# A change to a kernel

A Trainium2 kernel in Tile. Each change is traced through the code before it is run; then its result is given, and at the end why.

## The inputs

From the reference program:

~~~python
D_MODEL = 1024
BATCH = 1
SEQ = 1024
DEPTH = 1
HEAD_DIM = 64
N_FOX_HEADS = 8
N_SB_HEADS = 8
FOX_WIDTH = N_FOX_HEADS * HEAD_DIM
SB_WIDTH = N_SB_HEADS * HEAD_DIM
MIX_WIDTH = FOX_WIDTH + SB_WIDTH
IN_COLS = 3 * FOX_WIDTH + 3 * SB_WIDTH + N_FOX_HEADS
Q_BLOCK = 128
N_MEM = 256
N_MEM_HEADS = 4
MEM_HEAD_DIM = D_MODEL // N_MEM_HEADS
D_FF = ((8 * D_MODEL // 3 + 255) // 256) * 256
CONV_WIDTH = 3
EPS = 1e-6
kernel_name = "hybrid_fox_stickbreak_memxattn_convffn"
_drawn_inputs = setup_inputs
def setup_inputs(seed: int = 0) -> dict:
    key = jax.random.key(seed)
    ks = jax.random.split(key, 24)
    f32 = jnp.float32
    def nrm(k, shape, fan_in):
        return jax.random.normal(k, shape, f32) * (fan_in ** -0.5)
    def gain(k, shape):
        return 1.0 + 0.02 * jax.random.normal(k, shape, f32)
    return {
        "x": jax.random.normal(ks[0], (BATCH, SEQ, D_MODEL), f32),
        "mem": jax.random.normal(ks[1], (BATCH, N_MEM, D_MODEL), f32),
        "attn_norm_g": gain(ks[2], (DEPTH, D_MODEL)),
        "w_in": nrm(ks[3], (DEPTH, D_MODEL, IN_COLS), D_MODEL),
        "b_forget": jnp.linspace(1.0, 6.0, N_FOX_HEADS, dtype=f32)[None, :]
                    + 0.1 * jax.random.normal(ks[4], (DEPTH, N_FOX_HEADS), f32),
        "fox_out_g": gain(ks[5], (DEPTH, FOX_WIDTH)),
        "sb_out_g": gain(ks[6], (DEPTH, SB_WIDTH)),
        "w_out": nrm(ks[7], (DEPTH, MIX_WIDTH, D_MODEL), MIX_WIDTH),
        "xattn_norm_g": gain(ks[8], (DEPTH, D_MODEL)),
        "mem_norm_g": gain(ks[9], (DEPTH, D_MODEL)),
        "w_mq": nrm(ks[10], (DEPTH, D_MODEL, D_MODEL), D_MODEL),
        "w_mkv": nrm(ks[11], (DEPTH, D_MODEL, 2 * D_MODEL), D_MODEL),
        "w_mo": nrm(ks[12], (DEPTH, D_MODEL, D_MODEL), D_MODEL),
        "ffn_norm_g": gain(ks[13], (DEPTH, D_MODEL)),
        "w_up": nrm(ks[14], (DEPTH, D_MODEL, 2 * D_FF), D_MODEL),
        "conv_w": nrm(ks[15], (DEPTH, CONV_WIDTH, 2 * D_FF), CONV_WIDTH),
        "conv_b": 0.02 * jax.random.normal(ks[16], (DEPTH, 2 * D_FF), f32),
        "w_down": nrm(ks[17], (DEPTH, D_FF, D_MODEL), D_FF),
        "final_norm_g": gain(ks[18], (D_MODEL,)),
    }
def setup_inputs(seed=0):
    import zlib
    import numpy as np
    out = dict(_drawn_inputs(seed))
    spreads = {}
    factors = {'attn_norm_g': 2.669,
     'fox_out_g': 5.226,
     'sb_out_g': 5.088,
     'xattn_norm_g': 8.0,
     'mem_norm_g': 8.0,
     'ffn_norm_g': 4.772,
     'conv_b': 4.984,
     'final_norm_g': 2.903}
    for name, (base, spread) in spreads.items():
        noise = np.random.default_rng([zlib.crc32(name.encode()), seed]).standard_normal(out[name].shape)
        drawn = base * np.exp(spread * noise) if base else spread * noise
        out[name] = __import__('jax').numpy.asarray(drawn.astype(out[name].dtype))
    for name, factor in factors.items():
        out[name] = (out[name] * factor).astype(out[name].dtype)
    return out
~~~

## The kernel

This version passes the check below. Parts that the changes do not touch are left out, as marked.

~~~python
from bisect import insort
from contextlib import ExitStack
from heapq import heappop, heappush
import concourse.bass as bass
import concourse.tile as tile
from concourse import mybir
from concourse._compat import with_exitstack
from concourse.masks import make_identity
F32 = mybir.dt.float32
F32R = mybir.dt.float32r
BF16 = mybir.dt.bfloat16
AF = mybir.ActivationFunctionType
# ... lines 13 to 16 left out
P = 128
D = 1024
KC = D // P
S = 1024
TB = S // P
# ... lines 22 to 28 left out
C_ATTN = 0
C_OUTG = 8
C_XATTN = 16
C_MEM = 24
C_FFN = 32
C_CW = 40
C_CB = C_CW + 3 * 2 * NFB
NPCOL = C_CB + 2 * NFB
class Step:
    def __init__(self, eng, length, f, after, take, give, at, late, lock, behind, seq):
        self.eng, self.length, self.f, self.after = eng, length, f, after
# ... lines 40 to 47 stand in the diff
                 len(self.steps))
        self.steps.append(s)
        return s
    def change(self, names, by):
        for n in names:
            self.bufs[n] += by
    def emit(self, upto=None):
        for s in self.steps[self.emitted:upto]:
            s.f()
            self.change(s.take, -1)
            self.change(s.give, 1)
            s.begin = s.end = 0.0
        self.emitted = len(self.steps) if upto is None else upto
    def run(self):
        left = self.steps[self.emitted:]
        due = {e: [] for e in ("PE", "ACT", "DVE", "POOL", "DMA")}
        free, locked = dict.fromkeys(due, 0.0), dict.fromkeys(due, 0.0)
        followers, missing, order, ending = {}, {}, [], []
        for s in left:
            fore = [p for p in s.after if p.end is None]
            missing[s.seq] = len(fore)
            for p in fore:
                followers.setdefault(p.seq, []).append(s)
            if not fore:
                insort(due[s.eng], (s.at, s.seq, 0.0, s))
        now, events = 0.0, [0.0]
        while len(order) < len(left):
            while ending and ending[0][0] <= now:
                self.change(heappop(ending)[2].give, 1)
            began = False
            for eng, q in due.items():
                if free[eng] > now:
                    continue
# ... lines 81 to 86 stand in the diff
                    slow = s.lock and other and locked[other] > now
                    del q[n]
                    s.begin = now
                    s.end = free[eng] = now + s.length * ((1.6 if eng == "DVE" else 1.3) if slow else 1.0)
                    if s.lock:
                        locked[eng] = s.end
                    self.change(s.take, -1)
                    heappush(ending, (s.end, s.seq, s))
                    heappush(events, s.end)
                    heappush(events, s.end + s.late)
# ... lines 97 to 103 stand in the diff
            if began:
                continue
            while events and events[0] <= now:
                heappop(events)
            assert events, "the steps wait for each other"
            now = events[0]
        return [s.f for s in order]
@with_exitstack
def hybrid_block(ctx, tc, x, mem, w, wf, pcol, bfg, fing, out):
    nc = tc.nc
    V, A, G, T = nc.vector, nc.scalar, nc.gpsimd, nc.tensor
    const = ctx.enter_context(tc.tile_pool(name="const", bufs=1))
    small = ctx.enter_context(tc.tile_pool(name="small", bufs=4))
    dram = ctx.enter_context(tc.tile_pool(name="dram", bufs=1, space=DRAM))
    x1_d = dram.tile([S, D], F32, name="x1_d")
    x2_d = dram.tile([S, D], F32, name="x2_d")
    a_d = [dram.tile([P, S], F32, name=f"a_d{n}") for n in range(NFB)]
# ... lines 121 to 139 left out
        V.tensor_scalar(out=dst[:, :n], in0=ss[:, :n], scalar1=1.0 / cnt, scalar2=EPS,
                        op0=ALU.mult, op1=ALU.add)
# ... lines 142 to 147 left out
    def make_w(rp, wp):
        def get(i, eng=G):
            hi = wp.tile([P, 1024], F32R, tag="whi", name=f"whi{i}")
            lo = wp.tile([P, 1024], F32R, tag="wlo", name=f"wlo{i}")
            for c in (slice(0, 512), slice(512, 1024)):
                raw = rp.tile([P, 512], F32, tag="wraw", name=f"wraw{i}", bufs=3)
# ... lines 154 to 163 left out
        T.matmul(o, lt[0], rt[0], start=start, stop=False)
        T.matmul(o, lt[0], rt[1], start=False, stop=False)
        T.matmul(o, lt[1], rt[0], start=False, stop=stop)
# ... lines 167 to 171 left out
        V.scalar_tensor_tensor(out=lo, in0=ps, scalar=scale, in1=hi.bitcast(F32),
                               op0=ALU.mult, op1=ALU.subtract)
    def norm_half(src_tiles, gcol, hi, lo, pst, wk, n=4, tags=(("T", 2),), xtag="xn", eng=V):
        ss = small.tile([P, 4], F32, tag="ss", bufs=2, name="ss")
        rs = small.tile([P, 4], F32, tag="rs", bufs=2, name="rs")
        xn = []
        for j in range(n):
            xs = src_tiles[j]
            t = wk.tile([P, D], F32, tag=xtag, name="xn")
# ... lines 181 to 187 left out
        for kc in range(KC):
            tg, nb = tags[kc % len(tags)]
# ... lines 190 to 194 left out
    wp = ctx.enter_context(tc.tile_pool(name="wp", bufs=2, reuse_waits="tile"))
# ... lines 196 to 199 left out
    V.memset(pad.tile([P, 56], F32, name="pad"), 0.0)
    tb_ = ctx.enter_context(tc.tile_pool(name="tb", bufs=1, side="right", reuse_waits="tile"))
    sqp = ctx.enter_context(tc.tile_pool(name="sqp", bufs=1, reuse_waits="tile"))
    slot_pool.update({0: ta, 3: ta, 1: tb_, 2: tb_})
    def slot(k, nm, kc=KC, dt=F32R):
        t = slot_pool[k].tile([P, 4096], dt, tag=f"t{k}", name=nm)
        return t.rearrange("p (k c) -> p k c", k=kc)
    qkp = {"f": ctx.enter_context(tc.tile_pool(name="qkf", bufs=2, reuse_waits="tile"))}
    vp = ctx.enter_context(tc.tile_pool(name="vp", bufs=3, reuse_waits="tile"))
    def slot_list(k, nm, kc=KC):
# ... lines 210 to 223 left out
    ps = att.enter_context(tc.tile_pool(name="ps", bufs=2, space=PSUM, reuse_waits="tile"))
    first_w = []
    hT = [half(0, 1, "h1_0"), half(2, 3, "h1_1")]
    with tc.tile_pool(name="nx", bufs=4, side="right", reuse_waits="tile") as nx:
# ... lines 228 to 254 left out
        G.affine_select(out=mask_f, in_=zb, compare_op=ALU.is_ge, fill=NEG, base=0,
                        pattern=[[-1, P]], channel_multiplier=1)
        G.affine_select(out=mask_s, in_=zb, compare_op=ALU.is_ge, fill=NEG, base=-1,
                        pattern=[[-1, P]], channel_multiplier=1)
    qkp["s"] = att.enter_context(tc.tile_pool(name="qks", bufs=2, reuse_waits="tile"))
    pp = att.enter_context(tc.tile_pool(name="pp", bufs=1, reuse_waits="tile"))
    sw = att.enter_context(tc.tile_pool(name="sw", bufs=2, reuse_waits="tile"))
# ... lines 262 to 267 left out
        V.tensor_tensor(wfl, wfr, wfh.bitcast(F32), op=ALU.subtract)
# ... lines 269 to 272 left out
            pf = ps.tile([P, 512], F32, tag="P", name="pf")
# ... lines 274 to 278 left out
        A.activation(fe, fe, AF.Exp, scale=-1.0)
        A.activation(fe, fe, AF.Ln, bias=1.0)
        V.tensor_scalar(out=fz, in0=fz, scalar1=-1.0, scalar2=0.0, op0=ALU.mult, op1=ALU.max)
        V.tensor_tensor_scan(out=fc, data0=fz, data1=fe, initial=0.0, op0=ALU.add, op1=ALU.add)
        nc.sync.dma_start(negc_d, fc)
    NT = 4
    R_STEP, T_OFF, T_LEN, W_LEAD, E_LEAD = 0.28, 0.698, 0.655, 1.688, 0.101
    plan = Plan({"P": 2, "S": 3, "T": 2, "O": 1, "th": NT, "tl": NT, "aw": 2, "ost": 2, "fx": 4, "raw": 3,
                 "hi": 0, "lo": 0, "negc": 2, "v": 3} | {f"p{i}": 1 for i in range(TB)})
    PE, ACT, DVE, POOL, DMA = "PE", "ACT", "DVE", "POOL", "DMA"
# ... lines 289 to 295 left out
    def prep(i, at):
        t = weights[i] = {}
        out_ = []
        for n, c in enumerate((slice(0, 512), slice(512, 1024))):
            def load(n=n, c=c):
                t["raw", n] = wp.tile([P, 512], F32, tag="wraw", name=f"wraw{i}", bufs=3)
                in_turn("load", lambda: nc.sync.dma_start(t["raw", n], w[i, :, c]))
            def high(n=n, c=c):
                if n == 0:
                    t["hi"] = wp.tile([P, 1024], F32R, tag="whi", name=f"whi{i}")
                A.activation(t["hi"][:, c], t["raw", n], AF.Copy)
            def low(n=n, c=c):
                if n == 0:
                    t["lo"] = wp.tile([P, 1024], F32R, tag="wlo", name=f"wlo{i}")
# ... lines 310 to 312 left out
            l_ = plan.add(DMA, 100, load, [], ["raw"], at=at, late=2600, behind=b_[0][0])
            h_ = plan.add(ACT, act(512), high, [l_], ["hi"] * (n == 0), at=at, behind=b_[0][1])
            o_ = plan.add(DVE, dve(512), low, [h_], ["lo"] * (n == 0), ["raw"], at=at, lock=True, behind=b_[0][2])
# ... lines 316 to 321 left out
    line = []
    def proj_v(pr, wi, pace, ready=None):
# ... lines 324 to 326 left out
                pvs[tb] = ps.tile([P, 512], F32, tag="P", name="pv")
# ... lines 328 to 343 left out
        h_ = []
        for tbs in ((0, 1), (2,), (3,), (4,), (5,), (6, 7)):
            for k in range(2):
                for tb in tbs:
# ... lines 348 to 353 left out
                    if k == 1:
                        x_ = plan.add(ACT, 2 * act(128), lambda tb=tb: high(tb), [line[-1]] + h_,
                                      ["v", "v"] * (tb == 0), at=at - E_LEAD)
                        h_ = [x_]
                        vdone[pr, tb] = plan.add(DVE, 2 * dve(128), lambda tb=tb: low(tb), [x_], [], ["P"], at=at - E_LEAD)
    def proj_qk(kind, pr, wi, pace, ready):
        nm, k2 = f"{kind}{pr}", k2s[kind]
        t_ = qks[kind, pr] = {}
        r = [slice(0, HD), slice(HD, P)]
        def products(which, th, kc):
            if kc == 0:
                t_["pq"] = ps.tile([P, 512], F32, tag="P", name="pq")
# ... lines 366 to 369 left out
        def high(which, th):
            c, pq = slice(th * 512, (th + 1) * 512), t_["pq", which, th]
            if th == 0:
                tg = "k1" if which else "q"
                t_[tg] = [qkp[kind].tile([P, S], F32R, tag=tg, name=f"{tg}{nm}{a}") for a in range(2)]
# ... lines 375 to 389 left out
        for which in range(2):
            for th in range(2):
# ... lines 392 to 398 left out
                h_ = plan.add(ACT, (2 + 2 * which) * act(512), lambda which=which, th=th: high(which, th), [line[-1]] + rows,
# ... lines 400 to 402 left out
    def proj_mem(wi, pace, ready):
        cell = {}
# ... lines 405 to 411 left out
        def keys(c, kc0):
            mT = cell["mT"]
            if kc0 == 0:
                cell["pk", c] = ps.tile([P, 512], F32, tag="P", name="pk")
# ... lines 416 to 419 left out
        def vals(nh, kc, mb):
            mT = cell["mT"]
            if kc == 0 and mb == 0:
# ... lines 423 to 425 left out
                cell["pv", nh] = [ps.tile([P, 512], F32, tag="P", name="pmv") for _ in range(2)]
# ... lines 427 to 429 left out
        def hi_lo(o, src, n, at):
            h_ = plan.add(ACT, act(n), lambda: A.activation(o()[0], src(), AF.Copy), [line[-1]], at=at - E_LEAD)
# ... lines 432 to 451 left out
    negcs, kindend, before, stored, rms = {}, [], [None], {}, []
    class Group:
        def __init__(self, kind, pr, a, g, m):
            self.kind, self.pr, self.a, self.g, self.m = kind, pr, a, g, m
            self.rows, self.sp = {}, {}
# ... lines 457 to 544 left out
        def values(self):
# ... lines 546 to 548 left out
            for kb in range(nkb):
# ... lines 550 to 554 left out
                h_ = [plan.add(ACT, act(n), lambda kb=kb, n=n: self.high(kb, n), t_ + h_, ["th"], at=at)]
                l_ = [plan.add(DVE, dve(n), lambda kb=kb, n=n: self.low(kb, n), h_ + l_, ["tl"], ["T"], at=at)]
                o_ = [plan.add(PE, 2 * mm(n), lambda kb=kb, n=n: self.apply(kb, n), l_ + o_ + [vdone[pr, kb]],
# ... lines 558 to 571 left out
            if pr > 0:
                q_ = plan.add(POOL if pr < 3 else DVE, 1280 if pr < 3 else dve(512), self.end7, [q_], [], ["ost"], at=at,
                              lock=True)
# ... lines 575 to 590 left out
        def apply(self, kb, n):
            if kb == 0:
                self.po = ps.tile([P, 512], F32, tag="O", name="po", bufs=1)
# ... lines 594 to 649 left out
        for kc in range(n):
# ... lines 651 to 671 left out
        at = spot[0] - 1 + spot[1] / (share[spot[0]] * 1e3)
# ... lines 673 to 775 left out
        for tb in range(TB):
            pm = ps.tile([P, 512], F32, tag="P", name="pm")
# ... lines 778 to 783 left out
    x1p = ctx.enter_context(tc.tile_pool(name="x1p", bufs=1, reuse_waits="tile"))
    xr = [x1p.tile([P, D], F32, tag=f"xr{tb}", name=f"xr{tb}") for tb in range(TB)]
    mid = ExitStack()
    wk = mid.enter_context(tc.tile_pool(name="wk", bufs=7, reuse_waits="tile"))
    ps = mid.enter_context(tc.tile_pool(name="ps2", bufs=3, space=PSUM, reuse_waits="tile"))
    wrk = mid.enter_context(tc.tile_pool(name="wrk", bufs=1, reuse_waits="tile"))
    waiting = []
    def evac_second(tb, nsl, pm):
        if nsl.start == 0:
# ... lines 793 to 799 left out
            for t, p_ in waiting:
# ... lines 801 to 804 left out
        V.scalar_tensor_tensor(out=xr[tb][:, nsl], in0=pm, scalar=rsg[1][:, tb:tb + 1], in1=xr[tb][:, nsl],
                               op0=ALU.mult, op1=ALU.add)
# ... lines 807 to 822 left out
                pq = ps.tile([P, 512], F32, tag="P", name="pqm", bufs=3)
# ... lines 824 to 827 left out
            p = wk.tile([P, D], F32, tag="xn", name="pm").rearrange("p (j m) -> p j m", j=4)
# ... lines 829 to 831 left out
                st = ps.tile([P, 512], F32, tag="S", name="stm", bufs=3)
# ... lines 833 to 856 left out
        pt = ps.tile([P, 512], F32, tag="T", name="ptm", bufs=2)
# ... lines 858 to 860 left out
    def head_values(c, hl):
        po = ps.tile([P, 512], F32, tag="P", name="pom", bufs=3)
        for mb in range(2):
            mm3(po, (mv[0][:, mb, c * P:(c + 1) * P], mv[1][:, mb, c * P:(c + 1) * P]), hl[mb], mb == 0, mb == 1)
        return po
    add, sub = ALU.add, ALU.subtract
    lo_, hi_ = slice(0, 512), slice(512, 1024)
    ngain = wrk.tile([P, 4], F32, name="ngain")
    V.tensor_scalar(out=ngain, in0=pc[:, C_FFN + 4:C_FFN + 8], scalar1=-1.0, scalar2=None, op0=ALU.mult)
    probs = mem_probs(0)
    omw = [slot(k, f"om0{n_}").rearrange("p k c -> p (k c)") for k, n_ in ((3, "h"), (0, "l"))]
    om = [[t[:, c * 512:(c + 1) * 512] for c in range(KC)] for t in omw]
    for h in range(4):
        hl = []
        for mb in range(2):
            pt = turn_probs(h, mb)
            hl.append(value_tiles(mb))
            split(*hl[mb], pt, 1.0)
        for c in (2 * h, 2 * h + 1):
            split(om[0][c], om[1][c], head_values(c, hl), -1.0)
# ... lines 881 to 887 stand in the diff
        return [t[:, h_] for t in ts for h_ in (lo_, hi_)]
    def pairs(t):
        return t[:, :512], t[:, 512:]
    def onto_a(dst, src):
        nc.gpsimd.dma_start(dst, src, accum_op=add)
    s1t, a22t = [[qkp["f"].tile([P, D], F32, tag=g, name=f"om1{g}{i}") for i in range(2)] for g in ("q", "k1")]
    s3t, s4t, u = [vp.tile([P, 2, 1024], F32, tag="v", name=f"mos{i}") for i in range(3)]
    s3t, s4t, u = [[t[:, i, :] for i in range(2)] for t in (s3t, s4t, u)]
    s1, a22, s3, a22n12, u = two(s1t), two(a22t), two(s3t), two(s4t), two(u)
    def om_pair(a, q, i):
        return omw[a][:, (4 * q + 2 * i) * 512:(4 * q + 2 * i + 2) * 512].bitcast(F32)
    def values_steps():
        cell, evs, chain_ = {}, [], []
        for h in range(4):
            need = []
            for mb in range(2):
                def turn(h=h, mb=mb):
                    cell["pt", mb] = turn_probs(h, mb)
                def high(h=h, mb=mb):
                    cell["hl", h, mb] = value_tiles(mb)
# ... lines 908 to 914 stand in the diff
                need += [h_, l_]
# ... lines 916 to 942 stand in the diff
        for n, c in enumerate((lo_, hi_)):
            def load(n=n, c=c):
                wmo[i, "raw", n] = wp.tile([P, 512], F32, tag="wraw", name=f"wraw{to + i}", bufs=3)
                nc.sync.dma_start(wmo[i, "raw", n], w[to + i, :, c])
            def high(n=n, c=c):
                if n == 0:
                    wmo[i] = [wp.tile([P, 1024], F32R, tag="whi", name=f"whi{to + i}")]
                A.activation(wmo[i][0][:, c], wmo[i, "raw", n], AF.Copy)
            def low(n=n, c=c):
                if n == 0:
# ... lines 953 to 959 stand in the diff
            wmo_steps.append([l_, h_, o_])
            out_ += [h_, o_]
        return out_
    ready_mo, pmos, chain_ = [[], []] + [weight_steps(i) for i in (2, 3)], {}, []
    u_steps, lo_steps = [], []
    for s in range(2):
        for j in range(4):
            for k in range(2):
                def prod(s=s, j=j, k=k):
                    if k == 0:
                        pmos[s, j] = ps.tile([P, 512], F32, tag="S", name="pmo", bufs=3)
                    wt = [wmo[2 * s + k][a].rearrange("p (k c) -> p k c", k=2) for a in range(2)]
                    for f in (2 * k, 2 * k + 1):
# ... lines 973 to 979 stand in the diff
                A.activation(u[j], pmos[0, j], AF.Copy, scale=-1.0)
            def evac_lo(s=s, j=j):
                V.tensor_tensor(xr[j][:, lo_], xr[j][:, lo_], pmos[s, j], op=sub)
            after = chain_
# ... lines 984 to 1003 stand in the diff
        banks_, chain_ = {}, []
        for f in range(4):
            o = {}
            pool, tg = (wk, ("xn", "xn")) if f % 2 else (wp, ("whi", "wlo"))
            take = ("xn", "xn") if f % 2 else ("hi", "lo")
            need = []
            at = at0 + 2.8 * f
            for m, (v, n_) in enumerate(((va, na), (vb, nb))):
                def high(m=m, v=v, f=f, o=o, pool=pool, tg=tg):
                    o[m] = pairs(pool.tile([P, 1024], F32R, tag=tg[m], name="mo" + "ab"[m]))
                    A.activation(o[m][0], v[f], AF.Copy)
                def low(m=m, v=v, f=f, o=o):
                    V.tensor_tensor(o[m][1], v[f], o[m][0].bitcast(F32), op=sub)
                h_ = on(ACT, ROUND, high, n_[f], [take[m]], at=at - 2)
                l_ = on(DVE, LOW, low, [h_], at=at - 2, lock=True)
                split_steps.setdefault((k, m), []).append(l_)
                need += [h_, l_]
            for j in range(4):
                def prod(f=f, j=j, o=o):
                    if f == 0:
                        banks_[j] = ps.tile([P, 512], F32, tag=tags[j], name="mo", bufs=2 if tags[j] == "T" else 3)
                    c = slice(j * P, (j + 1) * P)
                    mm3(banks_[j], (o[0][0][:, c], o[0][1][:, c]), o[1], f == 0, f == 3)
                chain_ = [on(PE, MM, prod, chain_ + need, [tags[j]] * (f == 0), list(take) * (j == 3), at=at + 0.7 * j)]
                if f == 3:
                    split_steps.setdefault((k, "out"), []).append(chain_[0])
        return banks_
    def each(steps, n):
        return [[steps[f // n]] for f in range(4)]
    finals = {j: [] for j in range(TB)}
    def outs(k, j, tag, *parts_, after=()):
        last = [split_steps[k, "out"][j], *after]
        for n, (rows, f_) in enumerate(parts_):
            last = [on(DVE, LOW, f_, last, [], [tag] * (n == len(parts_) - 1), at=outs_at)]
            for r_ in rows:
                finals[r_].append(last[0])
# ... lines 1040 to 1077 stand in the diff
    def retile(k, nm, dt=F32):
        return x1p.tile([P, D], dt, tag=f"xr{k}", name=nm)
    tiles = {}
    def lazy(name, make):
        if name not in tiles:
            tiles[name] = make()
        return tiles[name]
    def b_views(q):
        return lazy(("b", q), lambda: views(slot((3, 0)[q], ("b11", "b21")[q]).rearrange("p k c -> p (k c)"), 8))
    ssr = [[small.tile([P, 4], F32, tag=g, bufs=2, name=g) for g in ("ss", "rs")] for _ in range(2)]
    xns, spills = {}, {}
    def norm_steps(th, at):
        out_ = []
        ss, rs = ssr[th]
        for j in range(4):
            row = 4 * th + j
            def square(j=j, row=row):
                xns[th, j] = wk.tile([P, D], F32, tag="xn", name="xn")
                A.activation(xns[th, j], xr[row], AF.Square, accum_out=ss[:, j:j + 1])
            def mean(j=j):
                V.tensor_scalar(out=rs[:, j:j + 1], in0=ss[:, j:j + 1], scalar1=1.0 / D, scalar2=EPS,
                                op0=ALU.mult, op1=ALU.add)
            def power(j=j):
                G.tensor_tensor(rs[:, j:j + 1], rs[:, j:j + 1], mhalf[:, :1], op=ALU.pow)
            def scale(j=j, row=row):
                V.tensor_scalar(out=xns[th, j], in0=xr[row], scalar1=rs[:, j:j + 1], scalar2=None, op0=ALU.mult)
            q_ = on(ACT, 1060, square, finals[row], ["xn"], at=at + j)
            q_ = on(DVE, 150, mean, [q_], at=at + j)
            q_ = on(POOL, 550, power, [q_], at=at + j - 3)
            out_.append(on(DVE, 760, scale, [q_], at=at + j))
            spills[row] = on(DMA, 100, lambda row=row: nc.sync.dma_start(x2_d[row * P:(row + 1) * P, :], xr[row]),
                             finals[row], at=at + j, late=3500)
        return out_
    def tr(th, kc):
        pt = ps.tile([P, 512], F32, tag="T", name="ptn", bufs=2)
# ... lines 1113 to 1119 stand in the diff
        def turn(kc=kc, cell=cell):
            cell["pt"] = tr(0, kc)
        def plain(kc=kc, cell=cell):
            f1[kc] = views(lazy(("f1", kc // 2), lambda: retile(kc // 2, f"f1{kc // 2}")), 2)[kc % 2]
            A.activation(f1[kc], cell["pt"], AF.Identity, scale=col(C_FFN + kc))
        def high(kc=kc, cell=cell):
            A.activation(b_views(kc // 4)[kc % 4], cell["pt"], AF.Identity, scale=col(C_FFN + kc))
        def low(kc=kc, cell=cell):
# ... lines 1128 to 1136 stand in the diff
        b_steps[kc] = [h_, l_]
    ops = [{}, {}]
    tmp = []
    def op_tile(e, o):
        def make():
            if o in ("a11", "a12"):
                return pairs(wp.tile([P, 1024], F32R, tag="whi" if o == "a11" else "wlo", name=f"{o}{e}"))
            if e == 0 and o != "s4":
                t = lazy("ops0", lambda: slot(1, "ops").rearrange("p k c -> p (k c)"))
                i = ("s1", "s2", "s3", "a22").index(o)
                return pairs(t[:, i * 1024:(i + 1) * 1024])
            if e == 1 and o == "s3":
                return pairs(sqp.tile([P, 1024], F32R, tag="sq", name="s31"))
            if e == 1 and o == "s4":
                return tuple(wrk.tile([P, 512], F32R, tag=g, name="s4" + g) for g in ("pth1", "ptl1"))
            return pairs(wk.tile([P, 1024], F32R, tag="xn", name=f"{o}{e}"))
# ... lines 1153 to 1166 left out
        eng.tensor_tensor(dst, a, b, op=op)
# ... lines 1168 to 1174 left out
        V.tensor_tensor(dst[1], src, dst[0].bitcast(F32), op=sub)
# ... lines 1176 to 1179 left out
    def prep_sums(n):
        o = ops[n % 2]
        r11, r12, r21, r22 = raws[n]
        m1, m2 = tmp[:2]
        G.tensor_tensor(m1, r21, r22, op=add)
        split_op(o["s1"], m1, A)
        G.tensor_tensor(m2, r11, m1, op=sub)
        split_op(o["s2"], m2, A)
        G.tensor_tensor(r21, r21, r11, op=sub)
        split_op(o["s3"], r21, A)
        G.tensor_tensor(r12, r12, m2, op=add)
# ... lines 1191 to 1200 left out
        for kc in range(4):
# ... lines 1202 to 1216 left out
                wraws[n, 1] = views(wk.tile([P, D], F32, tag="xn", name="raw_v1"), 2)
# ... lines 1218 to 1221 left out
    def high_low(n, o, src, after, at, eng, take=()):
# ... lines 1223 to 1227 left out
        h_ = on(eng, ROUND if eng == ACT else 640, high, after, take, at=at, lock=eng == POOL)
        l_ = on(DVE, LOW, lambda: V.tensor_tensor(ops[n][o][1], src(), ops[n][o][0].bitcast(F32), op=sub), [h_],
# ... lines 1230 to 1232 left out
    def gate_steps(n, g_, after, at):
        for k, o in enumerate(("a11", "a12")):
            high_low(n, o, lambda k=k: wraws[n, 0][k], [g_] + after, at + k, POOL, [("hi", "lo")[k]])
    def sum_steps(n, g_, v_, at, free, take):
        def total(dst, a, b, op, after, at):
            return [on(POOL, SUM, lambda: G.tensor_tensor(dst(), a(), b(), op=op), after, at=at, lock=True)]
# ... lines 1239 to 1241 left out
            return lambda: wraws[n, a][k]
        x_ = total(m, r_(1, 0), r_(1, 1), add, [g_, v_] + free.get("m", []), at)
        a_ = high_low(n, "s1", m, x_ + free["s1"], at, ACT, take.get("s1", ()))
        x_ = total(m, r_(0, 0), m, sub, a_, at + 1)
        high_low(n, "s2", m, x_ + free["s2"], at + 1, ACT, take.get("s2", ()))
        z_ = total(r_(0, 1), r_(0, 1), m, add, op_steps[n, "a12"] + x_, at + 2)
        high_low(n, "s4", r_(0, 1), z_ + free["s4"], at + 2, ACT, take.get("s4", ()))
        y_ = total(r_(1, 0), r_(1, 0), r_(0, 0), sub, x_, at + 3)
        high_low(n, "s3", r_(1, 0), y_ + free["s3"], at + 3, ACT, take.get("s3", ()))
        high_low(n, "a22", r_(1, 1), [v_] + free["a22"], at + 4, POOL, take.get("a22", ()))
    mo_raw = [q_ for l_ in wmo_steps for q_ in l_]
    g0, v0 = load_steps(0, ([evs[7]], [evs[7]]), (["m0"], ["m1"]), (60, 61))
    tmps = on(DMA, 0, lambda: tmp.extend(wp.tile([P, 512], F32, tag="wraw", name=f"tmp{i}", bufs=3) for i in range(3)),
              mo_raw, ["raw"] * 3, at=60, late=0)
    gate_steps(0, g0, [split_steps[4, m][0] for m in range(2)], 80)
    free = split_steps[6, 1] + t4s
    sum_steps(0, g0, v0, 86, {"m": [tmps], "s1": free, "s2": free, "s3": free, "a22": free, "s4": []}, {"s4": ["xn"]})
    norm1 = norm_steps(1, 85)
    t_steps = {}
    def rest(i):
        if "rest" not in tiles:
            t = [qkp["f"].tile([P, 1024], F32R, tag=g, name=f"bt_{g}", bufs=b) for g, b in
                 (("q", 2), ("q", 2), ("k1", 2), ("k1", 2), ("k20", 1))]
            t = sum([views(t_, 2) for t_ in t], [])
            for n in range(3):
                t += views(vp.tile([P, 2, 1024], F32R, tag="v", name=f"bt_v{n}").rearrange("p k c -> p (k c)"), 4)
            tiles["rest"] = t
        return tiles["rest"][i]
    def t_view(q, i):
        if q == "t1":
# ... lines 1272 to 1276 left out
        n = ("b22", "t3", "t4").index(q) * 8 + i
        return rest(n) if n < 22 else lazy("t4x", lambda: views(wk.tile([P, D], F32R, tag="xn", name="t4x"), 2))[n - 22]
    def t_plain(q, k):
        if q == "t1":
            return views(lazy(("t1", k // 2), lambda: retile(4 + k // 2, f"t1f{k // 2}")), 2)[k % 2]
        return views(lazy(("t2", k // 2), lambda: retile(6, "t2f0") if k < 2 else
                          wk.tile([P, D], F32, tag="xn", name="t2f1")), 2)[k % 2]
    def t_split(q, k, src, after, at, take=()):
        def high():
            A.activation(t_view(q, k), src(), AF.Copy)
        def low():
            V.tensor_tensor(t_view(q, 4 + k), src(), t_view(q, k).bitcast(F32), op=sub)
# ... lines 1289 to 1295 stand in the diff
        def first_t(k=k):
            V.scalar_tensor_tensor(out=t_plain("t1", k), in0=pts[k], scalar=col(C_FFN + k), in1=f1[k],
                                   op0=ALU.mult, op1=sub)
        x_ = on(PE, 436, turn, norm1, ["T"], at=82 + k)
        t_steps["t1f", k] = on(DVE, 650, first_t, [x_, f_steps[k], spills[4 + k // 2]], [], ["T"], at=88 + k)
        t_split("t1", k, lambda k=k: t_plain("t1", k), [t_steps["t1f", k], evs[7]], 89 + k)
    for k in range(4):
        def turn(k=k):
            pts[4 + k] = tr(1, 4 + k)
        def second_t(k=k):
            V.scalar_tensor_tensor(out=t_plain("t2", k), in0=pts[4 + k], scalar=ngain[:, k:k + 1], in1=t_plain("t1", k),
                                   op0=ALU.mult, op1=add)
        def high(k=k):
            A.activation(t_view("b22", k), pts[4 + k], AF.Identity, scale=col(C_FFN + 4 + k))
        def low(k=k):
            V.scalar_tensor_tensor(out=t_view("b22", 4 + k), in0=pts[4 + k], scalar=col(C_FFN + 4 + k),
                                   in1=t_view("b22", k).bitcast(F32), op0=ALU.mult, op1=sub)
        x_ = last_turn = on(PE, 436, turn, norm1, ["T"], ["xn"] * 4 * (k == 3), at=86 + k)
        y_ = on(DVE, 650, second_t, [x_, t_steps["t1f", k], spills[6]], ["xn"] * (k == 2), at=92 + k)
        h_ = on(ACT, 45 + ROUND, high, [x_] + kept, at=92 + k)
        t_steps["b22", k] = [h_, on(DVE, 650, low, [h_, y_], [], ["T"], at=92.5 + k)]
        t_steps["t2f", k] = y_
        t_split("t2", k, lambda k=k: t_plain("t2", k), [y_] + split_steps[4, 1] + split_steps[3, 1], 93 + k)
        if k % 2:
            for q in range(2):
                def onto_f1(q=q, i=k // 2):
                    onto_a(tiles["f1", 2 * q + i], tiles["t2", i])
                accs["t", q, k // 2] = on(POOL, STORE, onto_f1, [t_steps["t2f", k - 1], y_] + [f_steps[4 * q + k - 1], f_steps[4 * q + k]],
                                          at=93 + k - 10, late=ADD)
    for q in range(2):
        for k in range(4):
            t_split(("t3", "t4")[q], k, lambda q=q, k=k: f1[4 * q + k], [accs["t", q, k // 2]] + kept, 101 + 3 * q + k / 2,
                    ["xn"] * (q == 1 and k == 2))
    on(DMA, 0, lambda: None, [accs["t", q, 1] for q in range(2)] + t_steps["t2", 2] + t_steps["t2", 3], [], ["xn"], at=90, late=0)
    g1, v1 = load_steps(1, ([tmps], [last_turn]), ([], ["xn"]), (66, 90))
    gate_steps(1, g1, [split_steps[4, m][2] for m in range(2)], 87)
    done0 = [q_ for o in ("s1", "s2", "s3", "s4", "a11", "a12", "a22") for q_ in op_steps[0, o]]
    sum_steps(1, g1, v1, 108, {"m": done0, "s1": [], "s2": [], "s3": done0, "s4": done0, "a22": []},
              {o: ["xn"] for o in ("s1", "s2", "a22")})
    def part_steps(n, k, op, q, tag, need, at):
        c_ = []
        for kc in range(4):
            def f_(kc=kc):
                v_ = b_views(("b11", "b21").index(q)) if q in ("b11", "b21") else {i: t_view(q, i) for i in (kc, 4 + kc)}
                part(n, k, op, v_, tag, kc)
            c_ = [on(PE, MM, f_, c_ + need[kc] + op_steps[n, op], [tag] * (kc == 0), at=at + 0.7 * kc)]
        return c_[0]
    cgs = [None, None]
    for n in range(2):
        x_ = [part_steps(n, "p1", "a11", "b11", "P", [b_steps[kc] for kc in range(4)], 85 + 5.6 * n),
              part_steps(n, "p2", "a12", "b21", "S", [b_steps[4 + kc] for kc in range(4)], 88 + 5.6 * n)]
        def copy(n=n):
            cgs[n] = retile(7, "cg1") if n else wk.tile([P, D], F32, tag="xn", name="cg0")
            A.activation(cgs[n][:, hi_], banks[n, "p1"], AF.Copy)
        def total(n=n):
            V.tensor_tensor(cgs[n][:, lo_], banks[n, "p2"], cgs[n][:, hi_], op=add)
        y_ = on(ACT, ROUND, copy, x_[:1] + ([spills[7], norm1[3]] if n else []), ["xn"] * (n == 0), ["P"], at=92 + 6 * n)
        on(DVE, LOW, total, [y_, x_[1]], [], ["S"], at=95 + 6 * n)
    for k, op, q, tag, at in (("p5", "s1", "t1", "P", 96), ("p6", "s2", "t2", "S", 99), ("p3", "s4", "b22", "T", 102),
                              ("p7", "s3", "t3", "P", 105), ("p4", "a22", "t4", "S", 108)):
# ... lines 1356 to 1360 left out
    b11, b21 = b_views(0), b_views(1)
    t1, t2, b22, t3, t4 = [[t_view(q, i) for i in range(8)] for q in ("t1", "t2", "b22", "t3", "t4")]
    cv, yg, yv = [retile(4 + i, nm) for i, nm in enumerate(("cv", "yg", "yv"))]
    def conv(y, c, cb):
        A.activation(y, c, AF.Identity, scale=col(C_CW + 2 * 2 * NFB + cb), bias=col(C_CB + cb))
        V.scalar_tensor_tensor(out=y[:, 1:], in0=c[:, :1023], scalar=col(C_CW + 2 * NFB + cb),
                               in1=y[:, 1:], op0=ALU.mult, op1=ALU.add)
        V.scalar_tensor_tensor(out=y[:, 2:], in0=c[:, :1022], scalar=col(C_CW + cb),
                               in1=y[:, 2:], op0=ALU.mult, op1=ALU.add)
# ... lines 1370 to 1403 left out
        V.scalar_tensor_tensor(out=yv[:, lo_], in0=yg[:, lo_], scalar=-1.0, in1=yv[:, lo_],
                               op0=ALU.mult, op1=ALU.mult)
# ... lines 1406 to 1420 left out
    lo_, hi_ = slice(0, 512), slice(512, 1024)
# ... lines 1422 to 1454 left out
    def dn_product(fa, fb, held=0, done=None):
        nonlocal step
        o = four()
        kept = []
# ... lines 1459 to 1484 left out
        A.activation(r1[j], o[j], AF.Copy, scale=-1.0)
# ... lines 1486 to 1506 left out
        V.tensor_tensor(ru[j], o[j], r1[j], op=add)
        for t, t_ in ((r7, ru), (ru, r5), (r5, r7)):
# ... lines 1509 to 1511 left out
        V.tensor_tensor(ru[j], ru[j], o[j], op=sub)
# ... lines 1513 to 1528 left out
        V.tensor_scalar(out=ss[:, 0:1], in0=ss[:, 0:1], scalar1=ss[:, 1:2], scalar2=None, op0=add)
        rsqrt_mean(rs, ss, 1, D)
        V.scalar_tensor_tensor(out=t, in0=t, scalar=rs[:, 0:1], in1=gb, op0=ALU.mult, op1=ALU.mult)
# ... lines 1532 to 1607 left out
~~~

## The check

Each version is built for the chip and then run in the instruction-level simulator with its race detector on. The run must end, and the outputs must be finite and agree with the reference within bounds. A version can fail by a data race, a semaphore race, a deadlock, NaN or inf, wrong values, a read of memory that it has not written, or a refusal by the build. The simulator fills memory that was never written with NaN and refuses most reads of bytes that still belong to an earlier tile. Tile gives a tile its slot at its first write; tiles of one tag take their slots in the order in which the code first writes them, while other ready work may be reordered; a deadlock over slots is found when the kernel is built.

## Change 1, to the kernel above

~~~diff
--- before.py
+++ after.py
@@ -40,8 +40,8 @@
         self.take, self.give, self.at, self.late, self.lock, self.behind, self.seq = take, give, at, late, lock, behind, seq
         self.begin = self.end = None
 class Plan:
-    def __init__(self, bufs):
-        self.bufs, self.steps, self.emitted = dict(bufs), [], 0
+    def __init__(self, bufs, ahead=None):
+        self.bufs, self.steps, self.emitted, self.ahead = dict(bufs), [], 0, ahead
     def add(self, eng, length, f, after=(), take=(), give=(), at=0.0, late=200, lock=False,
             behind=None):
         s = Step(eng, length, f, list(after), list(take), list(give), at, late, lock, behind,
@@ -81,6 +81,9 @@
                 for n, (_, _, ready, s) in enumerate(q):
                     if ready > now or s.behind is not None and s.behind.begin is None:
                         continue
+                    if self.ahead is not None and now < (s.at - self.ahead) * 1e3:
+                        heappush(events, (s.at - self.ahead) * 1e3)
+                        continue
                     if any(self.bufs[b] < s.take.count(b) for b in s.take):
                         continue
                     other = {"DVE": "POOL", "POOL": "DVE"}.get(eng)
@@ -97,7 +100,7 @@
                     for f in followers.get(s.seq, ()):
                         missing[f.seq] -= 1
                         if not missing[f.seq]:
-                            insort(due[f.eng], (f.at, f.seq, max(p.end + p.late for p in f.after), f))
+                            insort(due[f.eng], (f.at, f.seq, max(p.end + p.late * (p.eng != f.eng) for p in f.after), f))
                     order.append(s)
                     began = True
                     break
@@ -881,7 +884,8 @@
     probs = mem_probs(1)
     to = ti0 + 8
     wmo = {i: getw(to + i) for i in range(2)}
-    mid_plan = Plan({"P": 3, "S": 3, "T": 2, "hi": 0, "lo": 0, "raw": 3, "xn": 3, "m0": 1, "m1": 1})
+    AHEAD = 12
+    mid_plan = Plan({"P": 3, "S": 3, "T": 2, "hi": 0, "lo": 0, "raw": 3, "xn": 3, "m0": 1, "m1": 1}, AHEAD)
     on = mid_plan.add
     MM, ROUND, LOW, SUM, STORE, ADD = 3 * 232, act(512), dve(512), 1300, 1050, 6000
     def two(ts):
@@ -908,7 +912,7 @@
                     A.activation(cell["hl", h, mb][0], cell["pt", mb], AF.Copy)
                 def low(h=h, mb=mb):
                     V.tensor_tensor(cell["hl", h, mb][1], cell["pt", mb], cell["hl", h, mb][0].bitcast(F32), op=sub)
-                at = 6.5 * h + 0.5 * mb - 3
+                at = 4 * h + 0.5 * mb
                 chain_ = [on(PE, 436, turn, chain_, ["T"], ["xn"] * mb, at=at, late=200)]
                 h_ = on(ACT, ROUND, high, chain_, [f"m{mb}"], at=at)
                 l_ = on(DVE, LOW, low, [h_], [], ["T"], at=at)
@@ -916,27 +920,34 @@
             for cc in range(2):
                 def prod(c=2 * h + cc, h=h):
                     cell["po", c] = head_values(c, [cell["hl", h, mb] for mb in range(2)])
-                def evac(c=2 * h + cc):
-                    for t in ((s3, s1), (a22, a22n12))[c // 4]:
-                        A.activation(t[c % 4], cell["po", c], AF.Copy)
+                c = 2 * h + cc
+                f, q = c % 4, c // 4
                 p_ = on(PE, 2 * MM, prod, need, ["P"], ["m0", "m1"] * cc, at=at)
-                evs.append(on(ACT, 2 * ROUND, evac, [p_], [], ["P"], at=at))
+                def plain(c=c, t=(s1, a22)[q][f]):
+                    A.activation(t, cell["po", c], AF.Copy)
+                def plus_high(c=c, t=(s3, a22n12)[q][f]):
+                    V.tensor_tensor(t, cell["po", c], om[0][c].bitcast(F32), op=add)
+                def plus_low(c=c, t=(s3, a22n12)[q][f]):
+                    V.tensor_tensor(t, t, om[1][c].bitcast(F32), op=add)
+                def onto_s1(c=c, t=s1[f]):
+                    V.tensor_tensor(t, cell["po", c], t, op=add)
+                a_ = [on(ACT, ROUND, plain, [p_], at=at)]
+                if q == 1:
+                    a_ += [on(DVE, LOW, onto_s1, [p_, made["s1", 0, f]], at=at)]
+                h_ = on(DVE, LOW, plus_high, [p_] + a_, [], ["P"], at=at)
+                made[("s1", "a22")[q], 0, f] = a_[0]
+                made["s1", q, f] = a_[-1]
+                made[("s3", "s4")[q], f] = on(DVE, LOW, plus_low, [h_], at=at + 3, lock=True)
+                evs.append(h_)
         return evs
+    made = {}
     evs = values_steps()
     accs = {}
     def accumulate(name, dst, src, after, at):
         accs[name] = on(POOL, STORE, lambda: onto_a(dst, src), after, at=at, late=ADD)
         return accs[name]
-    for i in range(2):
-        accumulate(("s3", 0, i), s3t[i], om_pair(0, 0, i), evs[2 * i:2 * i + 2], 20)
-    for i in range(2):
-        accumulate(("s3", 1, i), s3t[i], om_pair(1, 0, i), [accs["s3", 0, i]], 21)
-    for i in range(2):
-        accumulate(("s1", 0, i), s1t[i], a22t[i], evs[2 * i:2 * i + 2] + evs[4 + 2 * i:6 + 2 * i], 30)
-    for a in range(2):
-        for i in range(2):
-            accumulate(("s4", a, i), s4t[i], om_pair(a, 1, i),
-                       evs[4 + 2 * i:6 + 2 * i] + ([accs["s4", 0, i]] if a else []), 36)
+    def both(dst, src):
+        return dst.rearrange("p (h c) -> p h c", h=2), src.unsqueeze(1).broadcast_to([P, 2, 512])
     wmo_steps = []
     def weight_steps(i):
         out_ = []
@@ -953,7 +964,7 @@
                     wmo[i].append(wp.tile([P, 1024], F32R, tag="wlo", name=f"wlo{to + i}"))
                 V.tensor_tensor(wmo[i][1][:, c], wmo[i, "raw", n], wmo[i][0][:, c].bitcast(F32), op=sub)
             b_ = wmo_steps[-1:] or [[None] * 3]
-            at = 6 * i - 6
+            at = 6
             l_ = on(DMA, 100, load, [], ["raw"], at=at, late=2600, behind=b_[0][0])
             h_ = on(ACT, ROUND, high, [l_], ["hi"] * (n == 0), at=at, behind=b_[0][1])
             o_ = on(DVE, LOW, low, [h_], ["lo"] * (n == 0), ["raw"], at=at, lock=True, behind=b_[0][2])
@@ -973,7 +984,7 @@
                         c = 4 * s + f
                         mm3(pmos[s, j], (om[0][c][:, j * P:(j + 1) * P], om[1][c][:, j * P:(j + 1) * P]),
                             (wt[0][:, f % 2, :], wt[1][:, f % 2, :]), f == 0, f == 3)
-                at = 4 + 3.2 * (4 * s + j)
+                at = (3 if s else -9) + 3 * (4 * s + j)
                 chain_ = [on(PE, 2 * MM, prod, chain_ + ready_mo[2 * s + k], ["S"] * (k == 0),
                              ["hi", "lo"] * (j == 3), at=at)]
             def evac_u(j=j):
@@ -984,20 +995,23 @@
             if s == 0:
                 u_steps.append(on(ACT, ROUND, evac_u, chain_, at=at))
                 after = u_steps[-1:]
-                accumulate(("u", j), xr[j][:, hi_], u[j], after, 45)
-            lo_steps.append(on(DVE, LOW, evac_lo, after, [], ["S"], at=at))
+                u_steps[-1].give.append("S")
+            else:
+                lo_steps.append(on(DVE, LOW, evac_lo, after, [], ["S"], at=at))
+                for h in range(2):
+                    accumulate(("u", h, j), *both(xr[4 * h + j], u[j]), lo_steps[-1:] + [u_steps[j]], 40 + 10 * h)
     wr = slot(1, "mow", dt=F32).rearrange("p k c -> p (k c)")
     wr = [wr[:, i * D:(i + 1) * D] for i in range(4)]
     wr += [qmp.tile([P, 2, 512], F32, tag=f"qm{a}", name=f"mow{a}{i}").rearrange("p k c -> p (k c)")
            for a in range(2) for i in range(2)]
-    loads = [on(DMA, 100, lambda t=t, i=i: nc.sync.dma_start(t, w[to + i]), at=8 + n, late=2600 + 1300)
+    loads = [on(DMA, 100, lambda t=t, i=i: nc.sync.dma_start(t, w[to + i]), at=8 + n / 10, late=9000 + 2300 * n)
              for n, (t, i) in enumerate(zip(wr, (0, 1, 4, 5, 6, 7, 2, 3)))]
     b11, b12, b22, b21 = [two(wr[2 * i:2 * i + 2]) for i in range(4)]
     def tt(eng, dst, a, b, op):
         return lambda: eng.tensor_tensor(dst, a, b, op=op)
     t1s = [on(DVE, LOW, tt(V, b11[f], b12[f], b11[f], sub), [loads[f // 2], loads[2 + f // 2]], at=24 + f, lock=True)
            for f in range(4)]
-    t3s = [on(DVE, LOW, tt(V, b12[f], b12[f], b22[f], sub), [loads[4 + f // 2], t1s[f]], at=22 + 2.7 * f, lock=True)
+    t3s = [on(DVE, LOW, tt(V, b12[f], b12[f], b22[f], sub), [loads[4 + f // 2], t1s[f]], at=58 + f, lock=True)
            for f in range(4)]
     split_steps = {}
     def mo_steps(k, va, vb, na, nb, tags, at0):
@@ -1040,38 +1054,48 @@
         return last
     def add_to(dst, o, j, op=add, back=False):
         return lambda: V.tensor_tensor(dst, dst if back else o[j], o[j] if back else dst, op=op)
-    o7 = mo_steps(7, s3, b12, each([accs["s3", 1, i] for i in range(2)], 2), [[t_] for t_ in t3s], "PSTP", 31)
+    for i in range(2):
+        accumulate(("s4x", i), s4t[i], s3t[i],
+                   [made[o_, f] for f in (2 * i, 2 * i + 1) for o_ in ("s3", "s4")], 36)
+    o5 = mo_steps(5, s1, b11, [[made["s1", 1, f]] for f in range(4)], [[t_] for t_ in t1s], "PSTP", 31)
     outs_at = 42.5
-    u7 = [outs(7, j, "PSTP"[j], ([], add_to(u[j], o7, j)), after=[accs["u", j]])[0] for j in range(4)]
-    for i in range(2):
-        accumulate(("s4x", i), s3t[i], s4t[i],
-                   split_steps[7, 0][2 * i:2 * i + 2] + [accs["s4", 1, i]], 43)
-    o5 = mo_steps(5, s1, b11, each([accs["s1", 0, i] for i in range(2)], 2), [[t_] for t_ in t1s], "STPS", 42)
-    outs_at = 53.5
     for j in range(4):
-        outs(5, j, "STPS"[j], ([j], add_to(xr[j][:, hi_], o5, j)), ([4 + j], add_to(xr[4 + j][:, hi_], o5, j)))
+        outs(5, j, "PSTP"[j], ([j], add_to(xr[j][:, hi_], o5, j)), ([4 + j], add_to(xr[4 + j][:, hi_], o5, j)))
     for a in range(2):
         for i in range(2):
             accumulate(("s2", a, i), s1t[i], om_pair(a, 0, i),
-                       split_steps[5, 0][2 * i:2 * i + 2] + ([accs["s2", 0, i]] if a else []), 50 + a)
-    t2s = [on(DVE, LOW, tt(V, b11[f], b22[f], b11[f], sub), [split_steps[5, 1][f]], at=58 + f, lock=True) for f in range(4)]
-    t4s = [on(POOL, SUM, tt(G, b21[f], b21[f], b11[f], sub), [loads[6 + f // 2], t2s[f]], at=66 + f, lock=True)
+                       split_steps[5, 0][2 * i:2 * i + 2] + ([accs["s2", 0, i]] if a else []), 39 + a)
+    t2s = [on(DVE, LOW, tt(V, b11[f], b22[f], b11[f], sub), [split_steps[5, 1][f], loads[4 + f // 2]], at=47 + f, lock=True)
            for f in range(4)]
-    o3 = mo_steps(3, s3, b22, each([accs["s4x", i] for i in range(2)], 2), [[loads[4 + f // 2]] for f in range(4)], "PSPS", 53)
+    t4s = [on(POOL, SUM, tt(G, b21[f], b21[f], b11[f], sub), [loads[6 + f // 2], t2s[f]], at=56 + f, lock=True)
+           for f in range(4)]
+    o3 = mo_steps(3, a22n12, b22, [[accs["s4x", f // 2]] for f in range(4)], [[loads[4 + f // 2]] for f in range(4)], "STPS",
+                  42)
+    outs_at = 53.5
+    for j in range(4):
+        outs(3, j, "STPS"[j], ([j], add_to(xr[j][:, hi_], o3, j, sub, True)))
+    def copies(k, o, dst):
+        c_ = []
+        for j in range(4):
+            def copy(j=j):
+                A.activation(dst[j], o[j], AF.Copy)
+            c_.append(on(ACT, ROUND, copy, [split_steps[k, "out"][j]] + split_steps[k, 0], [], ["PSPS"[j]] * (k == 7), at=outs_at))
+            finals[4 + j].append(accumulate((k, j), *both(xr[4 + j], dst[j]), c_[-1:], outs_at + 1))
+        return c_
+    o6 = mo_steps(6, s1, b11, each([accs["s2", 1, i] for i in range(2)], 2), [[t_] for t_ in t2s], "PSPS", 53)
     outs_at = 64.5
+    c_ = copies(6, o6, s1)
     for j in range(4):
-        outs(3, j, "PSPS"[j], ([j], add_to(xr[j][:, hi_], o3, j, sub, True)))
-    o6 = mo_steps(6, s1, b11, each([accs["s2", 1, i] for i in range(2)], 2), [[t_] for t_ in t2s], "PSPS", 64)
+        outs(6, j, "PSPS"[j], ([j], add_to(xr[j][:, hi_], o6, j)), after=[c_[j]])
+    o7 = mo_steps(7, s3, b12, [[made["s3", f], accs["s4x", f // 2]] for f in range(4)], [[t_] for t_ in t3s], "PSPS", 64)
     outs_at = 75.5
-    for j in range(4):
-        l_ = outs(6, j, "PSPS"[j], ([j], add_to(xr[j][:, hi_], o6, j)), ([], add_to(u[j], o6, j)), after=[u7[j]])
-        for c in (hi_, lo_):
-            finals[4 + j].append(accumulate(("v", j, c.start), xr[4 + j][:, c], u[j], l_, 76))
-    o4 = mo_steps(4, a22, b21, [[evs[4 + f]] for f in range(4)], [[t_] for t_ in t4s], "PSPS", 75)
+    copies(7, o7, s3)
+    o4 = mo_steps(4, a22, b21, [[made["a22", 0, f]] for f in range(4)], [[t_] for t_ in t4s], "PSPS", 75)
     outs_at = 86
     for j in range(4):
         outs(4, j, "PSPS"[j], ([4 + j], add_to(xr[4 + j][:, lo_], o4, j)))
-        finals[j] += lo_steps[4:][j:j + 1] + [accs["u", j]]
+        for h in range(2):
+            finals[4 * h + j].append(accs["u", h, j])
     ti = to + 8
     def views(t, n):
         return [t[:, i * 512:(i + 1) * 512] for i in range(n)]
@@ -1113,7 +1137,7 @@
         for j in range(4):
             T.transpose(pt[:, j * P:(j + 1) * P], xns[th, j][:, kc * P:(kc + 1) * P], ident)
         return pt
-    norm0 = norm_steps(0, 78)
+    norm0 = norm_steps(0, 66)
     f1, b_steps, f_steps = {}, {}, {}
     for kc in range(KC):
         cell = {}
@@ -1128,9 +1152,9 @@
             b = b_views(kc // 4)
             V.scalar_tensor_tensor(out=b[4 + kc % 4], in0=cell["pt"], scalar=col(C_FFN + kc),
                                    in1=b[kc % 4].bitcast(F32), op0=ALU.mult, op1=sub)
-        at = 80 + 0.5 * kc
+        at = 72 + 1.2 * kc
         t_ = on(PE, 436, turn, norm0, ["T"], ["xn"] * 4 * (kc == KC - 1), at=at)
-        free = [accs["s2", a, i] for a in range(2) for i in range(2)] + [accs["s4", a, i] for a in range(2) for i in range(2)]
+        free = [accs["s2", a, i] for a in range(2) for i in range(2)] + [accs["s4x", i] for i in range(2)]
         h_ = on(ACT, 45 + ROUND, high, [t_] + free, at=at)
         l_ = on(DVE, 650, low, [h_], at=at)
         f_steps[kc] = on(ACT, 45 + ROUND, plain, [t_, l_, spills[kc // 2]], [], ["T"], at=at)
@@ -1289,7 +1313,7 @@
         h_ = on(ACT, ROUND, high, after, take, at=at)
         t_steps[q, k] = [h_, on(DVE, LOW, low, [h_], at=at, lock=True)]
     pts = {}
-    kept = split_steps[6, 0] + split_steps[4, 0] + split_steps[3, 0] + [accs["v", j, c] for j in range(4) for c in (0, 512)]
+    kept = split_steps[6, 0] + split_steps[4, 0] + split_steps[3, 0] + [accs[k, j] for k in (6, 7) for j in range(4)]
     for k in range(4):
         def turn(k=k):
             pts[k] = tr(1, k)
~~~

### Trace

1. Hunks in the diff's order.
- `Plan` gains `ahead`; `run` holds a step until `(s.at - ahead)*1e3`, and drops `late` between steps on one engine.
- `mid_plan` gets `AHEAD = 12`; `at` values move in `values_steps`, `weight_steps`, the `pmos` loop, `loads`, `t3s`.
- `evac` is replaced by `plain`, `onto_s1` and `plus_high` on bank `po` (tag P), and by `plus_low`, which works in SBUF. The accumulates s3, ("s1",0), s4 go. New `made`, `both`.
- For s == 0, `evac_lo` goes and `evac_u` gives S. New ("u",h,j) accumulates u[j] broadcast into both halves of `xr[4h+j]`.
- Product order becomes 5, 3, 6, 7, 4. `s4x` now adds s3t into s4t. `copies` writes o6 into s1 and o7 into s3, then accumulates into `xr[4+j]`.
- `free` and `kept` lists change.

2. Scheduler termination. A held step pushes its release time into `events`, so `now` advances and the assert still has an event. `run` returns one list of closures, and Tile derives the waits from the order they are traced in. A fault therefore needs a wrong trace order, wrong algebra, a slot cycle or an illegal operand.

3. Operand algebra. Write A11 = om[0..3], A12 = om[4..7] (hi+lo), V1 = po for c 0..3, V2 = po for c 4..7.
- Old: s3 = V1+A11, s1 = V1+V2, a22 = V2, s3 after s4x = s3 + V2 + A12.
- New, q=0: `plain` gives s1 = V1; `plus_high` and `plus_low` give s3 = V1+hi+lo.
- New, q=1: a22 = V2; `onto_s1` gives s1 = V1+V2; a22n12 = V2+A12; s4x gives a22n12 += s3.
- o3 now reads `a22n12`, the same sum as before. o7 reads s3, which is no longer modified.

4. Output algebra. u = −pmos[0] = −p1.
- Old: xr[j].lo = −p1−p2; xr[j].hi = u+o5−o3+o6; xr[4+j].hi = o5+u+o7+o6; xr[4+j].lo = u+o7+o6+o4.
- New: xr[j].lo = u−p2; xr[j].hi = u+o5−o3+o6; xr[4+j] gets u, o6, o7 on both halves, plus o5 on hi and o4 on lo.
All four agree.

5. Weight operands. Is b12 intact when read? `t1s` reads b12 before `t3s` overwrites it, through `t1s[f]`. `t2s` overwrites b11 after `split_steps[5,1][f]` and now names `loads[4+f//2]` for b22. That dependence formerly came through t3s and o7, and the added entry replaces it. `t4s` reads b11 after `t2s`; b22 is never written after its load.

6. `made` keys. For h=0,1 (q=0): ("s1",0,f) = plain, written twice with the same step. For h=2,3: `made["s1",0,f]` exists when `onto_s1` is added; ("a22",0,f) = plain, ("s1",1,f) = onto_s1, ("s4",f) = plus_low. Every later lookup has its key.

7. Overwrites in trace order.
- `s2` adds into s1t after `split_steps[5,0]`, which follows `made["s1",1,f]`.
- `copies(6)` overwrites s1[j] after all `split_steps[6,0]`; `copies(7)` overwrites s3[j] after all `split_steps[7,0]`, which follow `accs["s4x"]`, the last other reader of s3t.
- `rest()` retakes q, k1 and v slots after `kept`. It covers s1, s3 (accs 6, 7), a22 (split 4) and a22n12 (split 3). u is read by ("u",h,j), absent from `kept`; the v tiles of `rest()` are first written by the t3 and t4 steps, which follow `norm1` through the t2f steps and `norm0` through `f_steps`, and `finals[4h+j]` holds `accs["u",h,j]`, so those reads are traced first.

8. Slots 3 and 0 (`omw`), retaken by `b_views` after `free`. Readers: `pmos` products precede ("u",h,j) and so `norm0`; `s2` is listed; `plus_high`/`plus_low` for every c precede s4x through `made["s3"/"s4", f]`. Dropping the s4 entries loses nothing.

9. Buffer counts. P: taken by `prod`, given by `plus_high`, the last reader of `po` since it follows `a_`. S for s=0: given by `evac_u`, now the only reader. o6: given by `outs` after the copy; o7: given by the copy, `(k == 7)`. "PSTP" and "STPS" match tags for 5 and 3. With "PSTP" two P banks of three, one S of three and one T of two are held; "STPS" takes two S, one T and one P, which are the rest, and o5's outs depend only on product 5. No cycle is visible here.

10. whi/wlo, two slots each, count starting at 0. wmo 0,1 are given at s=0, j=3. Weight steps 2,3 have at=6 and the first `mo_steps` high for f=0 has at=29, held until 17 µs and needing values steps h=2. Could product 5 take "hi" before weight 3 does? It would give it back at j==3 of its own f without needing s=1, so no cycle arises either way.

11. PSUM access. `plain` (ACT) and `onto_s1`, `plus_high` (DVE) read one bank; `onto_s1` has no plan edge to `plain`. The Trainium skill, PSUM — Partial Sum Buffer, states that two engines reading one bank quadrant together collide. Tile serializes same-bank pairs of different engines within a tensor, which covers this. Each new DVE op has at most one PSUM input. `om` is read through `bitcast(F32)`.

12. The broadcast accumulate. `both` gives dst [128,2,512] over a whole xr row and src with a stride-0 middle dim. The Trainium skill, DMA: Bandwidth & Descriptors, allows a repeating source, forbids a destination named twice, and requires GpSimd for accumulation; `onto_a` issues from `nc.gpsimd`, both sides are SBUF fp32, dim 0 stays the partitions. Whether the builder accepts `broadcast_to` on an accumulating DMA is not shown by printed lines.

13. Accumulates beside other writes to xr. ("u",0,j) now touches xr[j].lo and follows `lo_steps[-1:]`. DVE outs on xr[j].hi and accumulates (6,j), (7,j) on xr[4+j] have no plan edges among them; all are additive, and Tile orders overlapping accesses of one tile by its access history. Readers `square` and `spills` follow `finals`, which lists o5, o3, o6, o4 outs, (6,j), (7,j) and u; `evac_lo` precedes the u steps. First writes of xr lie in the earlier `evac_second` lines, partly left out.

14. The "xn" count. `norm0` moved to at=66 takes four xn while products 7 and 4 take two at odd f. Could they starve each other? Start 3, plus 4 from `turn` gives 7. Squares hold 4, leaving 3 for a pair; the release at kc=7 needs T banks freed by `plain`, which waits on `free` and spills, none needing xn from products 7 or 4. `cg0` and s4 take one each, at 92 and 88 minus 12; with both and the four squares held, one is left, but kc=7 still completes independently and releases four. `retile(kc//2)` follows `spills[kc//2]`, hence all writers of xr[0..3].

15. The first `Plan` keeps `ahead=None` but loses same-engine `late`, so the attention trace order shifts. It still honours `after` and counts; lines 452 to 775 holding those steps are mostly left out.

16. Weighing. Algebra, trace order and counts close on printed lines. Remaining risks are a slot cycle from the reordered schedule and builder acceptance of the broadcast DMA, neither shown. The riskiest new access is the stride-0 accumulate into `xr[4h+j]`, ordered by `lo_steps[-1:] + [u_steps[j]]` and by `finals[4 * h + j].append(accs["u", h, j])`. The forecast is a pass.

Verdict before the run: it passes the check (chance of passing: 66 in 100).

### Result

The version deadlocked.

~~~text
DeadlockException: Deadlock detected!
Tile ops_9614 (needed by I-9615, InstTensorScalarPtr from kernel.py::1251) is waiting for a slot of tag 't1' of pool 'tb' (bufs=1); all of that tag's slots are held by mow_8927.
If the tiles on a line above must be live at the same time, raise bufs= for their tag or give some of them another tag.
  line 1628, in kernel: with _tile.TileContext(nc, schedule_with_timeline_sim=True) as tc:
~~~

## Trying a fix

The message says that `ops_9614`, the tile of `slot(1, "ops")`, waits for the single slot of tag `t1`, held by `mow_8927`. That tile is `slot(1, "mow")`, whose four rows are b11 and b12. The first writes of `ops` wait on `free = split_steps[6, 1] + t4s`, which covers b11 only. Before the change product 7, the reader of b12, came first. The change moves `o7 = mo_steps(7, s3, b12, ...)` behind product 6 and moves `t3s`, which writes b12, to at=58, but leaves this list. Nothing then orders `a22` or `s1` of `sum_steps(0, ...)` after the b12 splits, so an `ops` write can be emitted before mow's last reads. A repair has to supply that order. `split_steps[7, 1]` does so, because each low follows its high and its `t3s` step.

~~~diff
--- before.py
+++ after.py
@@ -1279,5 +1279,5 @@
               mo_raw, ["raw"] * 3, at=60, late=0)
     gate_steps(0, g0, [split_steps[4, m][0] for m in range(2)], 80)
-    free = split_steps[6, 1] + t4s
+    free = split_steps[7, 1] + split_steps[6, 1] + t4s
     sum_steps(0, g0, v0, 86, {"m": [tmps], "s1": free, "s2": free, "s3": free, "a22": free, "s4": []}, {"s4": ["xn"]})
     norm1 = norm_steps(1, 85)
~~~

All four operands kept in `ops` take `free`, so each first write now follows every read of b12 as well as of b11. Product 7 depends on no sum step, so the new edges close no loop. The other retaken slots seem covered by `norm0`, `norm1` and `kept`. What remains is a later fault that the build error hid, most likely around the broadcast accumulates or a left-out line. Chance of passing: 77 in 100.

The patched version passed the check.

The run confirms that the one added list closes the slot deadlock and that no later fault shows; the patched version was not run on a chip. The patch cures the fault for the check. Because `ops` is one tile, all four operands need the order; `s2` and `s3` also have it through `s1`. It gives up no overlap, since `ops` can have the slot only after product 7's splits have read b12. The try's "covers b11 only" holds for the splits alone: through `t4s`, `t2s` and `split_steps[5, 1]` the old list also follows the reads of b12 in `t1s`.

## Why change 1 failed

A tile whose tag has bufs=1 gets its slot only when the earlier tile is released, and that takes every access to the earlier tile. So the first write of the next tile must be able to come after the last read of the earlier one. When the plan traces that write first, the build still succeeds if the read can be ordered ahead of it; here it could not, and the message does not name what held the read back. Before the change no printed plan edge ensured the order for `b12`. The `at` values, 31 for product 7 against 86 for `sum_steps`, favoured it but ensured nothing, and the change narrows them to 64 against 86.

On a chip. The build stops while the instructions are being ordered, so no program exists and nothing reaches a chip.

The trace in hindsight. No step visited slot 1. Step 8 checked "Slots 3 and 0 (`omw`), retaken by `b_views` after `free`" and stopped there. Step 5 asked "Is b12 intact when read?" only against `t1s` and `t3s`, and never asked which tile retakes its slot.

The printed code showed it: `slot(1, "mow", ...)` and `slot(1, "ops")` share a tag, and the unchanged gating list was in print, while step 1 had itself noted that product 7 now comes after 6.

Step 5 also says that the `b22` dependence of `t2s` "formerly came through t3s and o7". No such plan edge is printed; the old `t2s` named only `split_steps[5, 1][f]`.

Step 16 listed a slot cycle among the risks "neither shown", although the lines with the missing edge were printed. Its sentence "Algebra, trace order and counts close on printed lines" is also false for the trace order.

To carry over. When a change reorders the consumers of views into a bufs=1 slot, find the next tile of that tag. Check that its gating list names the new last reader or a step that follows it, even where that list lies outside the diff.
